# A change to a kernel

A Trainium2 kernel in Tile for eight cores. Each change is traced through the code before it is run; then its result is given, and at the end why.

## The inputs

From the reference program:

~~~python
D_MODEL = 1024
BATCH = 1
SEQ = 512
DEPTH = 2
POOL_WIDTH = 256
POOL_GROUPS = 4
POOL_GROUP_DIM = POOL_WIDTH // POOL_GROUPS
POOL_WINDOWS = (2, 4, 8, 16)
ATTN_HEADS = 4
ATTN_QK_DIM = 64
ATTN_V_DIM = 2 * ATTN_QK_DIM
ATTN_QK_WIDTH = ATTN_HEADS * 2 * ATTN_QK_DIM
ATTN_WIDTH = ATTN_HEADS * ATTN_V_DIM
Q_BLOCK = 128
LRU_WIDTH = 256
LRU_BLOCKS = 4
LRU_BLOCK_DIM = LRU_WIDTH // LRU_BLOCKS
LRU_CONV_WIDTH = 4
LRU_C = 8.0
LRU_DIRECTIONS = 2
N_BRANCH = 3
D_FF = 2816
NORM_EPS = 1e-6
SUBLN_EPS = 1e-5
IN_SPLITS = (POOL_WIDTH, ATTN_QK_WIDTH, ATTN_QK_WIDTH, ATTN_WIDTH, LRU_WIDTH, LRU_WIDTH, N_BRANCH * D_MODEL)
IN_WIDTH = 256 + 512 + 512 + 512 + 256 + 256 + 3 * 1024
kernel_name = "hybrid_pool_diffattn_rglru_encoder"
_first_inputs = setup_float32
_narrow_inputs = setup_float32
~~~

The reference program's inputs, by name, type and shape, before any split over the cores:

~~~text
x: bfloat16 [1, 512, 1024]
ffn1_norm: bfloat16 [2, 1024]
ffn1_w_in: bfloat16 [2, 1024, 5632]
ffn1_w_out: bfloat16 [2, 2816, 1024]
mix_norm: bfloat16 [2, 1024]
w_in: bfloat16 [2, 1024, 5376]
pool_w: bfloat16 [2, 4, 64, 64]
pool_scale: bfloat16 [2, 256]
attn_lambda: bfloat16 [2, 4, 64]
attn_subln: bfloat16 [2, 128]
lru_conv_w: bfloat16 [2, 4, 256]
lru_conv_b: bfloat16 [2, 256]
lru_w_a: bfloat16 [2, 2, 4, 64, 64]
lru_b_a: bfloat16 [2, 2, 256]
lru_w_x: bfloat16 [2, 2, 4, 64, 64]
lru_b_x: bfloat16 [2, 2, 256]
lru_lambda: bfloat16 [2, 2, 256]
w_branch_pool: bfloat16 [2, 256, 1024]
w_branch_attn: bfloat16 [2, 512, 1024]
w_branch_lru: bfloat16 [2, 256, 1024]
merge_bias: bfloat16 [2, 3, 1024]
w_out: bfloat16 [2, 1024, 1024]
ffn2_norm: bfloat16 [2, 1024]
ffn2_w_in: bfloat16 [2, 1024, 5632]
ffn2_w_out: bfloat16 [2, 2816, 1024]
final_norm: bfloat16 [1024]
~~~

## The kernel

This version passes the check below. Parts that the changes do not touch are left out, as marked.

~~~python
import math
import numpy as np
import concourse.bass as bass
from concourse import mybir
AF = mybir.ActivationFunctionType
OP = mybir.AluOpType
AX = mybir.AxisListType
BF = mybir.dt.bfloat16
F32 = mybir.dt.float32
I32 = mybir.dt.int32
GROUPS = [list(range(8))]
ALL8 = ("core_a", "core_b", "hbm")
PAIR4 = ("core_a", "core_b")
D, S, F, L = 1024, 512, 2816, 2
# ... lines 15 to 33 left out
def _consts():
# ... lines 35 to 49 left out
    sel = np.zeros((2, 64, 128), np.float32)
# ... lines 51 to 56 left out
    ident = np.eye(128, dtype=np.float32)
    fold = np.zeros((64, 32), np.float32)
    for i in range(32):
        fold[i, i] = 0.5
        fold[32 + i, i] = 0.5
    qm = np.zeros((2, 128, 2), np.float32)
# ... lines 63 to 65 left out
def kernel(tc, ins, outs):
# ... lines 67 to 72 left out
    sel_d = nc.inline_tensor(sel_np.astype(ml_dtypes.bfloat16), name="conv_sel")
    ident_d = nc.inline_tensor(ident_np.astype(ml_dtypes.bfloat16), name="ident_c")
    fold_d = nc.inline_tensor(fold_np.astype(ml_dtypes.bfloat16), name="fold_c")
    qm_d = nc.inline_tensor(qm_np, name="query_mask")
    pid = nc.sync.snap(nc.sync.partition_id())
    hid = nc.sync.snap(pid // 2)
    par = nc.sync.snap(pid % 2)
# ... lines 80 to 88 left out
    ):
        def pst(shape=(128, 512), dt=F32, name="ps"):
            return pp.tile(list(shape), dt, name=name, tag="ps")
        def dma(o, i, eng=None):
            return (eng or nc.sync).dma_start(out=o, in_=i)
        def gated(anchor, fns):
            for k, fn in enumerate(fns):
                r = fn()
                if k == 0 and anchor is not None:
                    tc.add_manual_dep(
                        r.ins, anchor.ins.name,
                        mybir.DependencyInfo(mybir.DependencyClass.Sync, mybir.DependencyReason.DATA),
                        reason="paced load")
# ... lines 102 to 116 left out
        def mix_loads(l):
# ... lines 118 to 135 left out
            gate = [lambda b=b: dma(wg[:, :, b, :], w[:, :, bass.ds(pid * 128 + 2304 + 1024 * b, 128)])
                    for b in range(3)]
            branch = [lambda h=h: dma(bl[64 * h + 32:64 * h + 64],
                                      ins["w_branch_lru"][l].rearrange("(t p) d -> p t d", p=32))
                      for h in range(2)]
            branch.append(lambda: dma(ba[:], ins["w_branch_attn"][l].rearrange("(t p) d -> p t d", p=128)))
            branch.append(lambda: dma(wom[:], ins["w_out"][l]))
            return proj, gate, branch
        xrow = wp.tile([64, D], BF, name="xrow")
        for h in range(2):
            dma(xrow[32 * h:32 * h + 32, :], ins["x"][0, bass.ds(pid * 32 + 256 * h, 32), :])
        ident = wp.tile([128, 128], BF, name="ident")
        dma(ident[:], ident_d[:, :], nc.scalar)
        gr = wp.tile([16, 128], BF, name="gr")
        gr2 = wp.tile([40, 128], BF, name="gr2")
        dma(gr[0:16], ins["ffn1_norm"].rearrange("l (t p) -> (l t) p", p=128), nc.scalar)
        ones = wp.tile([128, 128], BF, name="ones")
        nc.vector.memset(ones[:], 1.0 / D)
        pr = wp.tile([32, 128], BF, name="pr")
        nc.vector.memset(pr[:], 0.0)
        epst = wp.tile([128, 1], F32, name="epst")
        nc.vector.memset(epst[:], 1e-5)
        epsn = wp.tile([128, 1], F32, name="epsn")
        nc.vector.memset(epsn[:], 1e-6)
        dmy = wp.tile([128, 1], F32, name="dmy")
        lamr = wp.tile([64, 2], BF, name="lamr")
        with nc.allow_non_contiguous_dma(reason="one column a layer"):
            dma(lamr[:], ins["lru_lambda"].rearrange("l a b -> (a b) l"), nc.scalar)
        al = wp.tile([128, 2, 4, 64], BF, name="al")
# ... lines 165 to 195 stand in the diff
            lambda: dma(bias[:], bias_d[bass.ds(pid, 1)].rearrange("o p t s -> (o p) t s")),
            lambda: dma(band[:], band_d[bass.ds(hid, 1)].rearrange("o p t s -> (o p) t s")),
        ]
        def newton_rsqrt(v, n, tag, iters=2):
            y = ap.tile([128, n], F32, name=f"ny{tag}", tag=f"ny{tag}")
            t = ap.tile([128, n], F32, name=f"nt{tag}", tag=f"nt{tag}")
            nc.vector.tensor_scalar(y[:].bitcast(I32), v.bitcast(I32), -0.5, float(0x5F3759DF),
                                    op0=OP.mult, op1=OP.add)
            yield
            for _ in range(iters):
                nc.vector.tensor_tensor(t[:], y[:], y[:], op=OP.mult)
                yield
                nc.vector.scalar_tensor_tensor(t[:], t[:], -0.5, v, op0=OP.mult, op1=OP.mult)
                yield
                nc.vector.scalar_tensor_tensor(y[:], t[:], 1.5, y[:], op0=OP.add, op1=OP.mult)
                yield
            return y
        GOFF = {("f1", 0): 0, ("f1", 1): 8, ("mx", 0): 16, ("mx", 1): 24, ("f2", 0): 32, ("f2", 1): 40,
                ("fin", 0): 48}
        gains = wp.tile([128, 56], F32, name="gains")
        last = {}
# ... lines 217 to 230 left out
        def send_x(cc, s, gt, k, xg):
            inc = cc.remote_dma_broadcast_einops(gt[0][k][:], xg[:].rearrange("p t i -> p (t i)"),
                                                 remote_sem=cc.sems[s + k], repeat="R p f -> S p R f")
# ... lines 234 to 253 left out
        def send_p(cc, s, r, sa, k):
            inc = cc.remote_dma_broadcast_einops(r[k][:], sa[k][:].rearrange("p s t i -> p s (t i)"),
                                                 remote_sem=cc.sems[s + k], rearrange="R p S f -> S p R f")
# ... lines 257 to 267 left out
        def post(h, r, x, gkey, res, cc=None, s=0, gt=None, quick=False, closing=None):
# ... lines 269 to 330 left out
            else:
                send_r(cc, s, gt, y[:])
                res["g"] = G(gt)
            if ctx:
                ctx.__exit__(None, None, None)
            yield "R"
        def steps(*fns):
            for f in fns:
                f()
                yield
        def table(fn):
            nc.scalar.activation(dmy[:], epst[:], fn)
        def warm(n):
            ps = pst()
            for _ in range(n):
                nc.tensor.matmul(ps[:, :128], lhsT=ones[:], rhs=ones[:], start=True, stop=True)
        def until(gen, label):
            for v in gen:
                if v == label:
                    return
        def weave(p, q):
            live = [p, q]
            while live:
                for z in list(live):
                    try:
# ... lines 356 to 362 stand in the diff
                for t in range(8):
                    last["mm"] = nc.tensor.matmul(ps[:n, :256], lhsT=wi[:, t, u, o:o + n], rhs=g[t],
                                                  start=(t == 0), stop=(t == 7))
            def act(ft, n, pg, pu):
                gt = ap.tile([128, 256], F32, name="gt", tag="gt")
                nc.vector.tensor_tensor(gt[:n], pg[:n, :256], g.rs[:n], op=OP.mult)
                sg = ap.tile([128, 256], F32, name="sg", tag="sg")
                nc.scalar.activation(sg[:n], gt[:n], AF.Silu)
                ut = ap.tile([128, 256], F32, name="ut", tag="ut")
                nc.vector.tensor_tensor(ut[:n], pu[:n, :256], g.rs[:n], op=OP.mult)
                yield
                nc.vector.tensor_tensor(hT[:n, ft], sg[:n], ut[:n], op=OP.mult)
                yield
            p0 = pst(), pst()
            mm(p0[0], 0, 0, 128)
            mm(p0[1], 1, 0, 128)
            yield
            a0 = act(0, 128, *p0)
            next(a0)
            p1 = pst(), pst()
            mm(p1[0], 0, 128, 128)
            mm(p1[1], 1, 128, 128)
            yield
            run(a0)
            a1 = act(1, 128, *p1)
            next(a1)
            p2 = pst(), pst()
            mm(p2[0], 0, 256, 96)
            yield
# ... lines 392 to 398 stand in the diff
                for ft in range(2):
                    for dp in range(4):
                        for j in range(2):
                            dt = 2 * dp + j
# ... lines 403 to 408 stand in the diff
                        nc.tensor.matmul(po[dp][:, 256 * j:256 * j + 256],
                                         lhsT=wo[:96, 2, 128 * dt:128 * dt + 128], rhs=hT[:96, 2],
                                         start=False, stop=True, skip_group_check=True)
                    evac(sa, po[dp], dp, 0.5)
                    if dp % 2:
                        send_p(cc, 0, r, sa, dp // 2)
            res["r"] = r
            yield
        LAM0 = [0.8 - 0.6 * math.exp(-0.3 * l) for l in range(L)]
        P = {}
        PV = {}
        def prep_tables():
            t = [wp.tile([64, 2], F32, name=f"sp{i}") for i in range(8)]
            nc.vector.tensor_scalar(t[0][:], lamr[:], -1.0, None, op0=OP.mult)
            nc.vector.tensor_tensor(t[1][:], t[0][:], lamr[:], op=OP.min)
            nc.scalar.activation(t[2][:], t[1][:], AF.Exp)
            yield
            lpr = mp.tile([128, 4, 64], F32, name="lpr")
            sm = mp.tile([128, 4], F32, name="lsm")
# ... lines 428 to 430 left out
            nc.vector.tensor_scalar(t[3][:], t[2][:], 1.0, None, op0=OP.add)
            nc.vector.tensor_reduce(sm[:], lpr[:], axis=AX.X, op=OP.add)
            ex = wp.tile([128, 4], F32, name="lex")
            nc.scalar.activation(ex[:], sm[:], AF.Exp)
            nc.scalar.activation(t[4][:], t[3][:], AF.Ln)
            table(AF.Silu)
            PV.update(t=t, ex=ex)
            yield
        def prep_params():
            pt = pst((128, 32), BF, "pt")
            nc.tensor.transpose(pt[:], pr[:], ident[:32, :32])
            pv = wp.tile([128, 32], F32, name="pv")
# ... lines 443 to 449 stand in the diff
            for l in range(L):
                pq = mp.tile([64, 8, 96], BF, name=f"pwT{l}")
                nc.gpsimd.memset(pq[:, :, 32:64], 0.0)
                pwT.append(pq)
# ... lines 454 to 461 stand in the diff
            for l in range(L):
                pt2 = pst((64, 4, 64), BF, "pt2")
                for g in range(4):
                    nc.tensor.transpose(pt2[:, g], pw[:, l, g], ident[:64, :64])
# ... lines 466 to 516 stand in the diff
                    ps = pst()
                    for r in range(4):
                        nc.tensor.matmul(ps[0:96, 128 * r:128 * r + 128], lhsT=pwT[l][:, 4 * q + r, :],
                                         rhs=bps[l][:, 2 * q + r // 2], start=True, stop=True)
                    nc.scalar.activation(wpl[0:96, 4 * q:4 * q + 4],
                                         ps[0:96].rearrange("p (r d) -> p r d", r=4), AF.Copy)
                P[l] = dict(nlam=nlam[:, l:l + 1], sp=[sc[:, i, l:l + 1] for i in range(2)],
                            br=hb[0:64, 12 + l:13 + l], bi=hb[64:128, 12 + l:13 + l],
                            mb=[hb[:, 24 + 3 * l + b:25 + 3 * l + b] for b in range(3)],
                            sub=sub[:, l:l + 1], dg=dg[:, 4 * l:4 * l + 4], cb=cb[:, l:l + 1], wpl=wpl,
                            lw=lw[64:128, l].rearrange("p a b -> p (a b)"))
        def mixer(l, g0, x, r1, res, pace):
            w, p = W["mix", l], P[l]
            g = [g0, None]
            LX = mp.tile([64, 515], BF, name="LX")
            nc.gpsimd.memset(LX[:, 0:2], 0.0)
            nc.gpsimd.memset(LX[:, 514:515], 0.0)
            GL = mp.tile([128, 256], F32, name="GL")
            nc.gpsimd.memset(GL[:], 0.0)
            GG = mp.tile([128, 256], F32, name="GG")
            KT = mp.tile([128, S], BF, name="KT")
            QF = mp.tile([128, 256], BF, name="QF")
            PT = mp.tile([32, S], BF, name="PT")
            VP = mp.tile([128, 4, 160], BF, name="VP")
            TG = mp.tile([128, 3, S], F32, name="TG")
            XF = mp.tile([128, S], BF, name="XF")
            tr = mp.tile([64, S], F32, name="tr")
            ti = mp.tile([64, S], F32, name="ti")
# ... lines 545 to 550 stand in the diff
                    eng.scalar_tensor_tensor(o, i0, 1.0, i1, op0=OP.add, op1=OP.mult)
                else:
                    eng.tensor_scalar(o, i0, 1.0, None, op0=OP.add)
                    eng.tensor_tensor(o, o, i1, op=OP.mult)
            def proj(h, wt):
                ps = pst()
                for t in range(8):
                    last["mm"] = nc.tensor.matmul(ps[:, :256], lhsT=w[wt][:, t, :], rhs=g[h][t],
                                                  start=(t == 0), stop=(t == 7))
                return ps
            def mulr(h, o, ps, a=0, b=128, sc=None):
                if sc is None:
                    nc.vector.tensor_tensor(o, ps[a:b, :256], g[h].rs[a:b], op=OP.mult)
                else:
                    nc.vector.scalar_tensor_tensor(o, ps[a:b, :256], sc, g[h].rs[a:b], op0=OP.mult, op1=OP.mult)
            def lx_evac(h, ps):
                last["lx"] = nc.vector.tensor_tensor(LX[:, 2 + 256 * h:258 + 256 * h], ps[0:64, :256],
                                                     g[h].rs[0:64], op=OP.mult)
            def lp_evac(h, ps):
                mulr(h, GL[64 * h + 32:64 * h + 64, :], ps, 64, 96)
                mulr(h, PT[:, 256 * h:256 * h + 256], ps, 96, 128)
            def vt_evac(h, ps):
# ... lines 573 to 584 stand in the diff
                for t in range(8):
                    nc.tensor.matmul(ps[:, o:o + 256], lhsT=w["wg"][:, t, b, :], rhs=g[h][t],
                                     start=(t == 0), stop=(t == 7))
                return ps
            def gate_mul(h, b, ps, o=0):
                nc.vector.tensor_tensor(TG[:, b, 256 * h:256 * h + 256], ps[:, o:o + 256], g[h].rs, op=OP.mult)
            def gate_act(h, b):
                v = TG[:, b, 256 * h:256 * h + 256]
                nc.scalar.activation(v, v, AF.Tanh, bias=p["mb"][b], scale=0.5)
            U = mp.tile([128, 256], F32, name="gu")
            def gelu_a():
                nc.gpsimd.tensor_tensor(U[:], GL[:], GL[:], op=OP.mult)
                nc.gpsimd.tensor_scalar(U[:], U[:], 0.044715, 1.0, op0=OP.mult, op1=OP.add)
                nc.gpsimd.tensor_tensor(U[:], U[:], GL[:], op=OP.mult)
            def gelu_b():
                nc.scalar.activation(U[:], U[:], AF.Tanh, scale=math.sqrt(2.0 / math.pi))
                add1_mul(nc.gpsimd, GG[:], U[:], GL[:])
            COL = [(0, 255), (255, 512)]
            def conv(k):
                c0, c1 = COL[k]
                ps = pst()
                for j in range(4):
                    nc.tensor.matmul(ps[:, :c1 - c0], lhsT=p["dg"][:, j], rhs=LX[:, c0 + j:c1 + j],
                                     start=(j == 0), stop=(j == 3))
                nc.scalar.activation(XF[:, c0:c1], ps[:, :c1 - c0], AF.Identity, bias=p["cb"])
            def lru_gate(k):
                c0, c1 = COL[k]
                ps = pst()
                nc.tensor.matmul(ps[:, :c1 - c0], lhsT=p["lw"], rhs=XF[64:128, c0:c1], start=True, stop=True)
                nc.scalar.activation(tr[:, c0:c1], ps[0:64, :c1 - c0], AF.Tanh, bias=p["br"], scale=0.5)
                nc.scalar.activation(ti[:, c0:c1], ps[64:128, :c1 - c0], AF.Tanh, bias=p["bi"], scale=0.5)
                nc.scalar.activation(th[:, c0:c1], tr[:, c0:c1], AF.Tanh, bias=p["sp"][1], scale=p["sp"][1])
            def lru_a(k):
                c0, c1 = COL[k]
                nc.scalar.activation(aa[:, c0:c1], tr[:, c0:c1], AF.Exp, bias=p["sp"][0], scale=p["sp"][0])
            def lru_i(k, eng):
                c0, c1 = COL[k]
                add1_mul(eng, ti[:, c0:c1], ti[:, c0:c1], XF[0:64, c0:c1])
            def lru_y(k, eng):
# ... lines 624 to 632 stand in the diff
            def scan_f(k):
                c0, c1 = COL[k]
                nc.vector.tensor_tensor_scan(hs[0:32, c0:c1], aa[0:32, c0:c1], ti[0:32, c0:c1],
                                             0.0 if k == 0 else hs[0:32, c0 - 1:c0], op0=OP.mult, op1=OP.add)
            pres = {}
            po1 = post(1, r1, x[1], ("mx", l), pres)
            pl = proj(0, "wl")
            pace(0)
            lx_evac(0, pl)
            pk = proj(0, "wk")
            pq = proj(0, "wq")
            conv(0)
            until(po1, "A")
# ... lines 646 to 684 stand in the diff
                    ps = pst()
                    nc.tensor.matmul(ps[:], lhsT=QT[64 * m:64 * m + 64, 128 * qt:128 * qt + 128],
                                     rhs=KT[64 * m:64 * m + 64, :], start=True, stop=True)
                    pss[qt, m] = ps
# ... lines 689 to 692 left out
            pv_ = proj(1, "wv")
            def soft(qt, m):
                sc = pss[qt, m]
                mn = mp.tile([128, 1], F32, name=f"mn{qt}{m}")
                nc.vector.tensor_tensor_reduce(sc[:], sc[:], bias[:, qt], -1.0, 1e30, OP.add, OP.min, mn[:])
                e = mp.tile([128, S], BF, name=f"e{qt}{m}")
                su = mp.tile([128, 1], F32, name=f"su{qt}{m}")
                nc.scalar.activation(e[:], sc[:], AF.Exp, bias=mn[:], scale=-1.0, accum_out=su[:])
                Ex[qt, m] = e, su
            def diag(qt, m):
                e, su = Ex[qt, m]
                rc = mp.tile([128, 1], F32, name=f"rc{qt}{m}")
                nc.vector.reciprocal(rc[:], su[:])
                if m == 1:
                    nc.vector.tensor_tensor(rc[:], rc[:], p["nlam"], op=OP.mult)
                d = mp.tile([128, 128], BF, name=f"dgm{qt}{m}")
                nc.vector.tensor_scalar(d[:], ident[:], rc[:], None, op0=OP.mult)
                dgs[qt, m] = d
# ... lines 711 to 730 stand in the diff
                    for m in range(2):
                        nc.tensor.matmul(ps[:, 128 * kt:128 * kt + 128],
                                         lhsT=Ex[qt, m][0][:, 128 * kt:128 * kt + 128], rhs=dgs[qt, m][:],
                                         start=(m == 0), stop=(m == 1))
                wt = ap.tile([128, S], BF, name="wt", tag="wt")
                nc.scalar.activation(wt[:], ps[:], AF.Copy)
                return wt
            oa = mp.tile([128, 2, 128], BF, name="oa")
            vs = mp.tile([128, 2], F32, name="vs")
            pa = None
            drs = []
            def att_v(qt, wt):
                po = pst()
# ... lines 744 to 748 left out
                nc.scalar.activation(vs[:, qt:qt + 1], vs[:, qt:qt + 1], AF.Sqrt, bias=epst[:], scale=1.0 / 128)
                return po
            def att_n(qt, po):
                nc.vector.tensor_copy(oa[:, qt], po[:, :128])
                y = ap.tile([128, 1], F32, name="ry", tag="ry")
                nc.vector.reciprocal(y[:], vs[:, qt:qt + 1])
# ... lines 755 to 766 stand in the diff
            wt1 = att_t(1)
            po0 = att_v(0, wt0)
            pq = pst()
            for h in range(2):
                sts = (0, 1, 2) if h == 0 else (1, 2, 3)
                for i, st in enumerate(sts):
# ... lines 773 to 794 stand in the diff
            g10 = gate(1, 0)
            for k, (dst, sr) in ((1, (ata, AT)), (0, (bla, BL))):
                inc = cc.remote_dma_broadcast_einops(dst[:], sr[:], remote_sem=cc.sems[k],
                                                     repeat="R p f -> S p R f")
                cc.wait_inc(cc.sems[k], inc, acquire=[dst[:]])
            bctx.__exit__(None, None, None)
            pace(2)
            rr, sas = [rtiles(h) for h in range(2)], [srcs(h) for h in range(2)]
            actx = block([t[:] for r in rr for t in r], "c")
# ... lines 804 to 810 stand in the diff
            g12 = gate(1, 2)
            gate_mul(1, 1, g10, 256)
            gate_act(1, 1)
            gate_mul(1, 0, g10)
            gate_act(1, 0)
            gate_mul(1, 2, g12)
            gate_act(1, 2)
            ya = pst()
# ... lines 819 to 822 left out
            ys = [(pst(), pst()) for _ in range(2)]
            for R in range(8):
                for h in range(2):
                    a = 64 * h
                    nc.tensor.matmul(ys[h][0][:, :256], lhsT=p["wpl"][a:a + 32, R], rhs=bla[a:a + 32, R, :],
                                     start=(R == 0), stop=(R == 7))
                    nc.tensor.matmul(ys[h][1][:, :256], lhsT=w["bl"][a + 32:a + 64, R],
                                     rhs=bla[a + 32:a + 64, R, :], start=(R == 0), stop=(R == 7))
            mgs = [ap.tile([128, 3, 256], BF, name="mg", tag="mg") for _ in range(2)]
            def merge_a(h):
                nc.vector.scalar_tensor_tensor(mgs[h][:, 0], TG[:, 1, 256 * h:256 * h + 256], 1.0,
                                               ya[:, 256 * h:256 * h + 256], op0=OP.add, op1=OP.mult)
# ... lines 835 to 854 left out
            q0 = [wom(0, dp) for dp in range(2)]
# ... lines 856 to 863 left out
            res["r"] = rr
        def run(f):
            for _ in f:
                pass
# ... lines 868 to 870 left out
        with block([o for gt in gts for o in outs_of(gt)], "b") as cc:
            pgt = pst((128, 16), BF, "pgt")
            nc.tensor.transpose(pgt[:], gr[0:16], ident[:16, :16])
            nc.vector.tensor_copy(gains[:, 0:16], pgt[:])
            next(pt1)
            pxt = pst((128, 8, 64), BF, "pxt")
            for t in range(8):
                nc.tensor.transpose(pxt[:, t, :], xrow[:, 128 * t:128 * t + 128], ident[:64, :64])
            sq = bp.tile([128, 8, 64], BF, name="sqi")
            for h in range(2):
                for k in range(2):
                    a, b = 4 * k, 4 * k + 4
                    xg = bp.tile([128, 4, 32], BF, name=f"xg{h}{k}", tag=f"xg{h}{k}")
                    last["xg"] = nc.vector.tensor_tensor(xg[:], pxt[:, a:b, 32 * h:32 * h + 32],
                                                         gain_bc(("f1", 0), a, b), op=OP.mult)
# ... lines 886 to 891 stand in the diff
            next(pt1)
            v = ap.tile([128, 64], F32, name="vi")
            nc.vector.tensor_scalar(v[:], ss[:], 1e-6, None, op0=OP.add)
            ng = newton_rsqrt(v[:], 64, "ni")
            try:
                while True:
                    next(ng)
            except StopIteration as e:
                y = e.value
            for h in range(2):
                send_r(cc, 3 * h, gts[h], y[:, 32 * h:32 * h + 32])
# ... lines 903 to 921 stand in the diff
        for l in range(L):
# ... lines 923 to 929 stand in the diff
                r0 = unit(0, g[0], "ffn1", l, pend)
# ... lines 931 to 938 stand in the diff
                    if l == 0:
                        gated(last["mm"], mix[0][1][2:] + const_loads[:1])
                    else:
                        gated(last["mm"], mix[1][2])
                if k == 1:
                    if l == 0:
                        gated(last["lx"], mix[0][2] + ffn_loads("ffn2", 0))
                    else:
                        gated(last["lx"], ffn_loads("ffn2", 1))
            mres = {}
            mixer(l, g[0], x, r1, mres, pace)
            x[1] = mres["x1"]
            q0, q1 = {}, {}
# ... lines 952 to 954 left out
            a = post(0, mres["r"][0], x[0], ("f2", l), q0, cc, 0, gts[0])
            b = post(1, mres["r"][1], x[1], ("f2", l), q1, cc, 3, gts[1], closing=pair)
            until(a, "A")
            until(a, "B")
            warm(10)
            until(a, "S")
            until(a, "R")
            until(b, "B")
            x[0], g[0] = q0["x"], q0["g"]
            if not last_l:
# ... lines 965 to 971 stand in the diff
            q0, q1 = {}, {}
            nk = ("fin", 0) if last_l else ("f1", l + 1)
            r1 = unit(1, g[1], "ffn2", l, post(0, r0, x[0], nk, q0))
            x[0], g[0] = q0["x"], q0.get("g")
            if not last_l:
                gated(last["evac"], mix[1][0])
            pres = q1
            pend = post(1, r1, x[1], nk, q1, quick=last_l)
            if last_l:
                table(AF.Sqrt)
        def finish(h, xn):
            po = pst((128, 2, 128), BF, "po")
            for q in range(4):
                for t in range(2):
                    nc.tensor.transpose(po[32 * q:32 * q + 32, t, :], xn[:, 2 * q + t, :], ident[:],
                                        tile_position=(0, 32 * q))
            ob = mp.tile([128, 256], BF, name=f"ob{h}")
            nc.vector.tensor_copy(ob[:], po[:].rearrange("p t i -> p (t i)"))
            og = mp.tile([128, 8, 256], BF, name=f"og{h}", tag=("bla", "ata")[h])
            exchange(og[:], ob[:], f"s{h}", repeat="R p f -> S p R f")
# ... lines 992 to 995 left out
        finish(0, q0["xn"])
        run(pend)
        finish(1, q1["xn"])
~~~

## The check

Each version is built for the chip and then run in the instruction-level simulator with its race detector on. The run must end, and the outputs must be finite and agree with the reference within bounds. A version can fail by a data race, a semaphore race, a deadlock, NaN or inf, wrong values, a read of memory that it has not written, or a refusal by the build. The simulator fills memory that was never written with NaN and refuses most reads of bytes that still belong to an earlier tile. Tile gives a tile its slot at its first write; tiles of one tag take their slots in the order in which the code first writes them, while other ready work may be reordered; a deadlock over slots is found when the kernel is built. The race detector takes semaphore waits and drains, with what follows from them, as order. Queue order serves between TensorE's matmuls and transposes, except in the row-tile case below; on another engine it does not order a compute instruction's write after an earlier compute instruction's read, whatever the distance. It also counts as data races, when nothing orders them, two engines on one PSUM bank and 32-partition quadrant, reads included; two matmuls from different row tiles of one tiling mode into one bank and quadrant; and two Pool instructions in which different Q7 cores both read or both write the same 16 partitions, the cores being counted from each operand's start partition. A wait on an engine's compute instruction covers its earlier compute instructions. Most reads of SBUF or PSUM bytes last written under another tensor's name are refused, padding included.

## Change 1, to the kernel above

~~~diff
--- before.py
+++ after.py
@@ -165,31 +165,32 @@
         dma(al[:], ins["attn_lambda"][:, :, :].unsqueeze(0).to_broadcast([128, 2, 4, 64]), nc.scalar)
         fw = ffn_loads("ffn1", 0)
         gated(None, fw[:4])
-        dma(pr[0:2], ins["attn_subln"][:, :])
-        dma(pr[2:10, 0:64], ins["lru_conv_w"].rearrange("l j c -> (l j) c"))
-        dma(pr[10:12, 0:64], ins["lru_conv_b"][:, :])
-        dma(pr[12:14, 0:64], ins["lru_b_a"].rearrange("l a b -> l (a b)"))
-        dma(pr[12:14, 64:128], ins["lru_b_x"].rearrange("l a b -> l (a b)"))
-        dma(pr[16:24, 0:64], ins["pool_scale"].rearrange("l (g c) -> (l g) c", g=4))
-        dma(pr[24:30], ins["merge_bias"].rearrange("l b d -> (l b) d"))
         sel = wp.tile([64, 128], BF, name="sel")
         pw = wp.tile([64, 2, 4, 64], BF, name="pw")
         lw = wp.tile([128, 2, 4, 32], BF, name="lw")
         bpr = wp.tile([64, 2, 4, 128], BF, name="bpr")
-        for l in range(L):
-            dma(pw[:, l], ins["pool_w"][l].rearrange("g c d -> c g d"))
-            dma(bpr[:, l], ins["w_branch_pool"][l].rearrange("(g c) d -> c g d", g=4))
-        dma(gr2[0:16], ins["mix_norm"].rearrange("l (t p) -> (l t) p", p=128))
-        dma(gr2[16:32], ins["ffn2_norm"].rearrange("l (t p) -> (l t) p", p=128))
-        dma(gr2[32:40], ins["final_norm"].rearrange("(t p) -> t p", p=128))
-        dma(sel[:], sel_d[bass.ds(par, 1)].rearrange("o c d -> (o c) d"))
         qm = wp.tile([128, 2], F32, name="qm")
-        dma(qm[:], qm_d[bass.ds(par, 1)].rearrange("o p t -> (o p) t"))
         fold = wp.tile([64, 32], BF, name="fold")
-        dma(fold[:], fold_d[:, :])
-        for l in range(L):
-            dma(lw[64:128, l, 0:2, :], ins["lru_w_a"][l, :, 0].rearrange("d c e -> c d e"))
-            dma(lw[64:128, l, 2:4, :], ins["lru_w_x"][l, :, 0].rearrange("d c e -> c d e"))
+        def small_loads():
+            dma(pr[0:2], ins["attn_subln"][:, :])
+            dma(pr[2:10, 0:64], ins["lru_conv_w"].rearrange("l j c -> (l j) c"))
+            dma(pr[10:12, 0:64], ins["lru_conv_b"][:, :])
+            dma(pr[12:14, 0:64], ins["lru_b_a"].rearrange("l a b -> l (a b)"))
+            dma(pr[12:14, 64:128], ins["lru_b_x"].rearrange("l a b -> l (a b)"))
+            dma(pr[16:24, 0:64], ins["pool_scale"].rearrange("l (g c) -> (l g) c", g=4))
+            dma(pr[24:30], ins["merge_bias"].rearrange("l b d -> (l b) d"))
+            for l in range(L):
+                dma(pw[:, l], ins["pool_w"][l].rearrange("g c d -> c g d"))
+                dma(bpr[:, l], ins["w_branch_pool"][l].rearrange("(g c) d -> c g d", g=4))
+            dma(gr2[0:16], ins["mix_norm"].rearrange("l (t p) -> (l t) p", p=128))
+            dma(gr2[16:32], ins["ffn2_norm"].rearrange("l (t p) -> (l t) p", p=128))
+            dma(gr2[32:40], ins["final_norm"].rearrange("(t p) -> t p", p=128))
+            dma(sel[:], sel_d[bass.ds(par, 1)].rearrange("o c d -> (o c) d"))
+            dma(qm[:], qm_d[bass.ds(par, 1)].rearrange("o p t -> (o p) t"))
+            dma(fold[:], fold_d[:, :])
+            for l in range(L):
+                dma(lw[64:128, l, 0:2, :], ins["lru_w_a"][l, :, 0].rearrange("d c e -> c d e"))
+                dma(lw[64:128, l, 2:4, :], ins["lru_w_x"][l, :, 0].rearrange("d c e -> c d e"))
         bias = wp.tile([128, 2, S], mybir.dt.float16, name="bias")
         band = wp.tile([128, 4, S], BF, name="band")
         const_loads = [
@@ -356,7 +357,7 @@
                         next(z)
                     except StopIteration:
                         live.remove(z)
-        def ffn(h, g, key, l, res):
+        def ffn(h, g, key, l, res, mid=None):
             wi, wo = W[key, l]
             hT = ap.tile([128, 3, 256], BF, name=f"hT{h}", tag=f"hT{h}")
             def mm(ps, u, o, n):
@@ -392,7 +393,11 @@
             run(a1)
             mm(p2[1], 1, 256, 96)
             yield
-            run(act(2, 96, *p2))
+            a2 = act(2, 96, *p2)
+            next(a2)
+            yield
+            run(a2)
+            yield
             r, sa = rtiles(h), srcs(h)
             with block([t[:] for t in r], f"s{h}") as cc:
                 po = [pst() for _ in range(4)]
@@ -403,6 +408,8 @@
                             nc.tensor.matmul(po[dp][:, 256 * j:256 * j + 256],
                                              lhsT=wo[:, ft, 128 * dt:128 * dt + 128], rhs=hT[:, ft],
                                              start=(ft == 0 and j == 0), stop=False, skip_group_check=True)
+                if mid:
+                    mid()
                 for dp in range(4):
                     for j in range(2):
                         dt = 2 * dp + j
@@ -443,7 +450,12 @@
             nc.vector.tensor_copy(pv[:], pt[:])
             pvb = wp.tile([128, 2], BF, name="pvb")
             nc.vector.tensor_copy(pvb[:], pt[:, 10:12])
-            PV.update(pv=pv, pvb=pvb)
+            PV.update(pv=pv)
+            pc = pst()
+            nc.tensor.matmul(pc[:, 0:2], lhsT=sel[:], rhs=pvb[0:64, :], start=True, stop=True)
+            cb = wp.tile([128, 2], F32, name="cb")
+            nc.vector.tensor_copy(cb[:], pc[:, 0:2])
+            PV["cb"] = cb
             dg = wp.tile([64, 8, 128], BF, name="dg")
             bps = [mp.tile([64, 4, 128], BF, name=f"bps{l}") for l in range(L)]
             pwT = []
@@ -454,8 +466,37 @@
                 for j in range(4 * l, 4 * l + 4):
                     nc.gpsimd.tensor_scalar(dg[:, j], sel[:], pv[0:64, 2 + j:3 + j], None, op0=OP.mult)
             PV.update(dg=dg, bps=bps, pwT=pwT)
-        def prep_pe():
-            pv, pwT, bps = PV["pv"], PV["pwT"], PV["bps"]
+        def prep_rest():
+            t, ex, pv, pwT, bps, dg, cb = (PV[k] for k in ("t", "ex", "pv", "pwT", "bps", "dg", "cb"))
+            hb = wp.tile([128, 32], F32, name="hb")
+            nc.vector.tensor_scalar(hb[:], pv[:], 0.5, None, op0=OP.mult)
+            for l in range(L):
+                for g in range(4):
+                    c = 16 + 4 * l + g
+                    nc.vector.tensor_scalar(bps[l][:, g], bpr[:, l, g], pv[0:64, c:c + 1], None, op0=OP.mult)
+            sub = wp.tile([128, 2], F32, name="sub")
+            for l in range(L):
+                nc.vector.tensor_scalar(sub[:, l:l + 1], pv[:, l:l + 1], 1.0 - LAM0[l], None, op0=OP.mult)
+            nlam = wp.tile([128, 2], F32, name="nlam")
+            for l in range(L):
+                nc.vector.tensor_tensor(nlam[:, l:l + 1], ex[:, 2 * l + 1:2 * l + 2], ex[:, 2 * l:2 * l + 1],
+                                        op=OP.subtract)
+            for l in range(L):
+                nc.vector.tensor_scalar(nlam[:, l:l + 1], nlam[:, l:l + 1], -LAM0[l], None, op0=OP.add)
+            nc.vector.tensor_scalar(t[5][:], t[3][:], -1.0, None, op0=OP.add)
+            nc.vector.tensor_scalar(t[6][:], t[5][:], 1e-30, None, op0=OP.max)
+            nc.vector.tensor_scalar(t[7][:], t[5][:], 0.0, None, op0=OP.is_equal)
+            nc.vector.reciprocal(t[6][:], t[6][:])
+            nc.vector.tensor_tensor(t[7][:], t[7][:], t[2][:], op=OP.mult)
+            nc.vector.tensor_tensor(t[6][:], t[6][:], t[2][:], op=OP.mult)
+            nc.vector.tensor_scalar(t[0][:], t[0][:], 0.0, None, op0=OP.max)
+            nc.vector.tensor_tensor(t[4][:], t[4][:], t[6][:], op=OP.mult)
+            nc.vector.tensor_tensor(t[4][:], t[4][:], t[7][:], op=OP.max)
+            nc.vector.tensor_tensor(t[4][:], t[4][:], t[0][:], op=OP.add)
+            sc = wp.tile([64, 2, 2], F32, name="spc")
+            for i, k in enumerate((-4.0, 4.0)):
+                nc.vector.tensor_scalar(sc[:, i], t[4][:], k, None, op0=OP.mult)
+            PV.update(hb=hb, sub=sub, nlam=nlam, sc=sc)
             pg2 = pst((128, 40), BF, "pgt2")
             nc.tensor.transpose(pg2[:], gr2[:], ident[:40, :40])
             nc.vector.tensor_copy(gains[:, 16:56], pg2[:])
@@ -466,51 +507,12 @@
                 v = pt2[:].rearrange("p g (c i) -> p (g c) i", c=2)
                 nc.scalar.activation(pwT[l][:, :, 0:32], v, AF.Copy)
                 nc.scalar.activation(pwT[l][:, :, 64:96], v, AF.Copy)
-            pc = pst()
-            nc.tensor.matmul(pc[:, 0:2], lhsT=sel[:], rhs=PV["pvb"][0:64, :], start=True, stop=True)
-            cb = wp.tile([128, 2], F32, name="cb")
-            nc.vector.tensor_copy(cb[:], pc[:, 0:2])
-            PV["cb"] = cb
-        def prep_rest():
-            t, ex, pv, pwT, bps, dg, cb = (PV[k] for k in ("t", "ex", "pv", "pwT", "bps", "dg", "cb"))
-            hb = wp.tile([128, 32], F32, name="hb")
-            nc.vector.tensor_scalar(hb[:], pv[:], 0.5, None, op0=OP.mult)
-            for l in range(L):
-                for g in range(4):
-                    c = 16 + 4 * l + g
-                    nc.vector.tensor_scalar(bps[l][:, g], bpr[:, l, g], pv[0:64, c:c + 1], None, op0=OP.mult)
-            yield
-            sub = wp.tile([128, 2], F32, name="sub")
-            for l in range(L):
-                nc.vector.tensor_scalar(sub[:, l:l + 1], pv[:, l:l + 1], 1.0 - LAM0[l], None, op0=OP.mult)
-            nlam = wp.tile([128, 2], F32, name="nlam")
-            for l in range(L):
-                nc.vector.tensor_tensor(nlam[:, l:l + 1], ex[:, 2 * l + 1:2 * l + 2], ex[:, 2 * l:2 * l + 1],
-                                        op=OP.subtract)
-            yield
-            for l in range(L):
-                nc.vector.tensor_scalar(nlam[:, l:l + 1], nlam[:, l:l + 1], -LAM0[l], None, op0=OP.add)
-            nc.vector.tensor_scalar(t[5][:], t[3][:], -1.0, None, op0=OP.add)
-            yield
-            nc.vector.tensor_scalar(t[6][:], t[5][:], 1e-30, None, op0=OP.max)
-            nc.vector.tensor_scalar(t[7][:], t[5][:], 0.0, None, op0=OP.is_equal)
-            yield
-            nc.vector.reciprocal(t[6][:], t[6][:])
-            nc.vector.tensor_tensor(t[7][:], t[7][:], t[2][:], op=OP.mult)
-            yield
-            nc.vector.tensor_tensor(t[6][:], t[6][:], t[2][:], op=OP.mult)
-            nc.vector.tensor_scalar(t[0][:], t[0][:], 0.0, None, op0=OP.max)
-            yield
-            nc.vector.tensor_tensor(t[4][:], t[4][:], t[6][:], op=OP.mult)
-            yield
-            nc.vector.tensor_tensor(t[4][:], t[4][:], t[7][:], op=OP.max)
-            yield
-            nc.vector.tensor_tensor(t[4][:], t[4][:], t[0][:], op=OP.add)
-            yield
-            sc = wp.tile([64, 2, 2], F32, name="spc")
-            for i, k in enumerate((-4.0, 4.0)):
-                nc.vector.tensor_scalar(sc[:, i], t[4][:], k, None, op0=OP.mult)
-            yield
+        def prep_mid():
+            prep_params()
+            prep_rest()
+        def prep_pe():
+            pwT, bps, hb, sub, nlam, sc, dg, cb = (
+                PV[k] for k in ("pwT", "bps", "hb", "sub", "nlam", "sc", "dg", "cb"))
             for l in range(L):
                 wpl = wp.tile([128, 8, 128], BF, name=f"wpl{l}")
                 for q in range(2):
@@ -545,6 +547,7 @@
             aa = mp.tile([64, S], F32, name="aa")
             th = mp.tile([64, S], F32, name="lth")
             hs = mp.tile([64, S], BF, name="hs")
+            SQ = mp.tile([64, 256], F32, name="SQ")
             BL = mp.tile([128, 256], BF, name="BL")
             def add1_mul(eng, o, i0, i1):
                 if eng is nc.vector:
@@ -573,12 +576,16 @@
                 vt = ap.tile([128, 256], BF, name="vt", tag="vt")
                 mulr(h, vt[:], ps)
                 return vt
-            def vp_build(h, vt):
-                pv = pst((128, 2, 160), BF, "pvt")
+            def vp_mm(h, vt, pool, pv=None):
+                pv = pv or pst((128, 2, 160), BF, "pvt")
                 for st in range(2):
-                    nc.tensor.transpose(pv[:, st, 0:128], vt[:, 128 * st:128 * st + 128], ident[:])
-                    nc.tensor.transpose(pv[:, st, 128:160], PT[:, 256 * h + 128 * st:256 * h + 128 * st + 128],
-                                        ident[:32, :32])
+                    if pool:
+                        nc.tensor.transpose(pv[:, st, 128:160],
+                                            PT[:, 256 * h + 128 * st:256 * h + 128 * st + 128], ident[:32, :32])
+                    else:
+                        nc.tensor.transpose(pv[:, st, 0:128], vt[:, 128 * st:128 * st + 128], ident[:])
+                return pv
+            def vp_copy(h, pv):
                 nc.vector.tensor_copy(VP[:, 2 * h:2 * h + 2], pv[:])
             def gate(h, b, ps=None, o=0):
                 ps = ps or pst()
@@ -624,9 +631,22 @@
                 c0, c1 = COL[k]
                 eng.tensor_tensor(tr[:, c0:c1], aa[:, c0:c1], aa[:, c0:c1], op=OP.mult)
                 add1_mul(eng, tr[:, c0:c1], tr[:, c0:c1], th[:, c0:c1])
-            def lru_sq(k):
-                c0, c1 = COL[k]
+            def lru_sq():
+                c0, c1 = COL[1]
                 nc.scalar.activation(th[:, c0:c1], tr[:, c0:c1], AF.Sqrt, scale=0.25)
+            def lru_sq_pool():
+                c0, c1 = COL[0]
+                v = tr[:, c0:c1]
+                y, t = th[:, c0:c1], SQ[:, c0:c1]
+                nc.gpsimd.tensor_scalar(v, v, 1e-30, None, op0=OP.max)
+                nc.gpsimd.tensor_scalar(y.bitcast(I32), v.bitcast(I32), -0.5, float(0x5F3759DF),
+                                        op0=OP.mult, op1=OP.add)
+                for m in (1.0, 0.5):
+                    nc.gpsimd.tensor_tensor(t, y, y, op=OP.mult)
+                    nc.gpsimd.tensor_tensor(t, t, v, op=OP.mult)
+                    nc.gpsimd.tensor_scalar(t, t, -0.5 * m, 1.5 * m, op0=OP.mult, op1=OP.add)
+                    nc.gpsimd.tensor_tensor(y, y, t, op=OP.mult)
+                nc.gpsimd.tensor_tensor(y, y, v, op=OP.mult)
             def lru_u(k, eng):
                 c0, c1 = COL[k]
                 eng.tensor_tensor(ti[:, c0:c1], ti[:, c0:c1], th[:, c0:c1], op=OP.mult)
@@ -646,39 +666,41 @@
             mulr(0, KT[:, 0:256], pk)
             pv_ = proj(0, "wv")
             until(po1, "B")
+            nc.vector.scalar_tensor_tensor(QF[:], pq[:, :256], qm[:, 0:1], g[0].rs, op0=OP.mult, op1=OP.mult)
+            vt = vt_evac(0, pv_)
             lru_gate(0)
             table(AF.Exp)
             lru_a(0)
             until(po1, "S")
+            vp0 = vp_mm(0, vt, False)
             g00 = gate(0, 0)
-            table(AF.Sqrt)
             until(po1, "R")
             res["x1"] = pres["x"]
             g[1] = pres["g"]
-            lru_y(0, nc.vector)
-            lru_sq(0)
-            table(AF.Exp)
-            vt = vt_evac(0, pv_)
-            nc.vector.scalar_tensor_tensor(QF[:], pq[:, :256], qm[:, 0:1], g[0].rs, op0=OP.mult, op1=OP.mult)
-            lru_i(0, nc.gpsimd)
-            lru_u(0, nc.gpsimd)
+            mulr(0, PT[:, 0:256], pl, 96, 128)
+            mulr(0, GL[32:64, :], pl, 64, 96)
+            gate_mul(0, 0, g00)
+            gate_act(0, 0)
             bla = mp.tile([128, 8, 256], BF, name="bla", tag="bla")
             ata = mp.tile([128, 8, 256], BF, name="ata", tag="ata")
             bctx = block([bla[:], ata[:]], "b")
             cc = bctx.__enter__()
             pl1 = proj(1, "wl")
+            vp_mm(0, vt, True, vp0)
             pk = proj(1, "wk")
             lx_evac(1, pl1)
             pace(1)
             pq = proj(1, "wq")
             mulr(1, KT[:, 256:512], pk)
-            mulr(0, GL[32:64, :], pl, 64, 96)
+            conv(1)
             mulr(1, GL[96:128, :], pl1, 64, 96)
-            conv(1)
+            mulr(1, PT[:, 256:512], pl1, 96, 128)
+            lru_y(0, nc.vector)
             QT = mp.tile([128, 256], BF, name="QT")
             nc.vector.scalar_tensor_tensor(QT[:], pq[:, :256], qm[:, 1:2], g[1].rs, op0=OP.mult, op1=OP.mult)
             nc.vector.tensor_tensor(QT[:], QT[:], QF[:], op=OP.add)
             gelu_a()
+            lru_i(0, nc.gpsimd)
             Ex, dgs, pss = {}, {}, {}
             def score(qt):
                 for m in range(2):
@@ -711,20 +733,17 @@
             soft(0, 0)
             soft(0, 1)
             gelu_b()
+            lru_sq_pool()
+            lru_u(0, nc.gpsimd)
             soft(1, 0)
             soft(1, 1)
             lru_y(1, nc.vector)
             table(AF.Sqrt)
-            lru_sq(1)
-            mulr(0, PT[:, 0:256], pl, 96, 128)
-            mulr(1, PT[:, 256:512], pl1, 96, 128)
-            vp_build(0, vt)
-            vt1 = vt_evac(1, pv_)
+            lru_sq()
             diag(0, 0)
             diag(0, 1)
-            gate_mul(0, 0, g00)
-            g01 = gate(0, 1)
-            gate(0, 2, g01, 256)
+            vp_copy(0, vp0)
+            vt1 = vt_evac(1, pv_)
             def att_t(qt):
                 ps = pst()
                 for kt in range(4):
@@ -755,12 +774,14 @@
                 dr = ap.tile([128, 128], BF, name="dr", tag="dr")
                 nc.vector.tensor_scalar(dr[:], ident[:], y[:], None, op0=OP.mult)
                 drs.append(dr)
+            g01 = gate(0, 1)
             wt0 = att_t(0)
-            vp_build(1, vt1)
             lru_i(1, nc.vector)
             diag(1, 0)
             diag(1, 1)
-            scan_f(0)
+            vp1 = vp_mm(1, vt1, False)
+            vp_mm(1, vt1, True, vp1)
+            vp_copy(1, vp1)
             lru_u(1, nc.vector)
             nc.vector.tensor_tensor_scan(hs[32:64, ::-1], aa[32:64, ::-1], ti[32:64, ::-1], 0.0,
                                          op0=OP.mult, op1=OP.add)
@@ -773,22 +794,24 @@
                     nc.tensor.matmul(pq[64 * h:64 * h + 32, :256], lhsT=VP[:, st, 128:160],
                                      rhs=band[:, st, 256 * h:256 * h + 256], start=(i == 0), stop=(i == 2))
             po1_ = att_v(1, wt1)
+            gate(0, 2, g01, 256)
+            att_n(0, po0)
+            att_n(1, po1_)
             for h in range(2):
                 nc.scalar.activation(BL[64 * h:64 * h + 32, :], pq[64 * h:64 * h + 32, :256], AF.Copy)
-            table(AF.Silu)
-            att_n(0, po0)
-            scan_f(1)
-            plr = pst()
-            for h in range(2):
-                nc.tensor.matmul(plr[64 * h + 32:64 * h + 64, :256], lhsT=fold[:],
-                                 rhs=hs[:, 256 * h:256 * h + 256], start=True, stop=True)
-            att_n(1, po1_)
             AT = mp.tile([128, 256], BF, name="AT")
             pa = pst()
             for qt in range(2):
                 nc.tensor.matmul(pa[:, 128 * qt:128 * qt + 128], lhsT=oa[:, qt], rhs=drs[qt][:],
                                  start=True, stop=True)
             nc.scalar.activation(AT[:], pa[:, :256], AF.Copy, scale=p["sub"])
+            table(AF.Silu)
+            scan_f(0)
+            scan_f(1)
+            plr = pst()
+            for h in range(2):
+                nc.tensor.matmul(plr[64 * h + 32:64 * h + 64, :256], lhsT=fold[:],
+                                 rhs=hs[:, 256 * h:256 * h + 256], start=True, stop=True)
             for h in range(2):
                 a, b = 64 * h + 32, 64 * h + 64
                 nc.vector.tensor_tensor(BL[a:b, :], plr[a:b, :256], GG[a:b, :], op=OP.mult)
@@ -804,7 +827,6 @@
             cc = actx.__enter__()
             gate_mul(0, 1, g01)
             gate_act(0, 1)
-            gate_act(0, 0)
             gate_mul(0, 2, g01, 256)
             gate_act(0, 2)
             gate(1, 1, g10, 256)
@@ -886,6 +908,7 @@
                     send_x(cc, 3 * h, gts[h], k, xg)
             nc.scalar.activation(sq[:], pxt[:], AF.Square)
             gated(last["xg"], fw[4:])
+            small_loads()
             warm(16)
             ss = sum_sq(sq)
             warm(16)
@@ -903,19 +926,24 @@
                 xt = ap.tile([128, 8, 32], F32, name=f"x{h}", tag=f"x{h}")
                 nc.vector.tensor_copy(xt[:], pxt[:, :, 32 * h:32 * h + 32])
                 x[h], g[h] = xt, G(gts[h])
-        def unit(h, g, key, l, pend=None, hooks=(), labels=("A", "B", "S", "R"), extra=None):
+        def unit(h, g, key, l, pend=None, hooks=(), labels=("A", "B", "S", None), mid=None):
             res = {}
-            f = ffn(h, g, key, l, res)
+            f = ffn(h, g, key, l, res, mid)
             hooks = list(hooks)
             for lab in labels:
                 next(f)
                 if hooks:
                     hooks.pop(0)()
-                if pend:
-                    if extra and lab == "R":
-                        weave(pend, extra)
-                    else:
-                        until(pend, lab)
+                if pend and lab:
+                    until(pend, lab)
+            if pend:
+                for _ in range(3):
+                    next(pend, None)
+                next(f)
+                for _ in range(3):
+                    next(pend, None)
+                next(f)
+                run(pend)
             run(f)
             return res["r"]
         mix = {0: mix_loads(0)}
@@ -923,7 +951,7 @@
             last_l = l + 1 == L
             if l == 0:
                 r0 = unit(0, g[0], "ffn1", 0, None,
-                          [lambda: gated(last["mm"], mix[0][0] + const_loads[1:]), prep_params])
+                          [lambda: gated(last["mm"], mix[0][0] + const_loads[1:])], mid=prep_mid)
                 prep_pe()
                 gated(last["evac"], mix[0][1][:2])
             else:
@@ -931,8 +959,7 @@
                 x[1], g[1] = pres["x"], pres["g"]
                 gated(last["evac"], mix[1][1])
             q0 = {}
-            r1 = unit(1, g[1], "ffn1", l, post(0, r0, x[0], ("mx", l), q0),
-                      extra=prep_rest() if l == 0 else None)
+            r1 = unit(1, g[1], "ffn1", l, post(0, r0, x[0], ("mx", l), q0))
             x[0], g[0] = q0["x"], q0["g"]
             def pace(k, l=l):
                 if k == 0:
@@ -965,7 +992,7 @@
                 loads = ffn_loads("ffn1", 1)
                 gated(last["xg"], loads[:3])
                 mix[1] = mix_loads(1)
-            r0 = unit(0, g[0], "ffn2", l, b, labels=("S", "R"))
+            r0 = unit(0, g[0], "ffn2", l, b, labels=("S", "R", None, None))
             x[1], g[1] = q1["x"], q1["g"]
             if not last_l:
                 gated(last["evac"], loads[3:])
~~~

### Trace

**Step 1. Hunks in order.**
- Small loads move into `small_loads()`, called after `gated(last["xg"], fw[4:])`. Targets: `pr`, `gr2`, `pw`, `bpr`, `lw`, `sel`, `qm`, `fold`.
- `ffn` gains `mid`, splits `act(2, ...)` over two more yields, and calls `mid()` with `po` half accumulated.
- `prep_params` takes over `pc`/`cb`. `prep_rest` loses its yields and gains the `pg2`/`pt2` transposes. `prep_pe` now holds only `wpl` and `P[l]`.
- The mixer gets `SQ` [64,256] F32. `vp_build` becomes `vp_mm` plus `vp_copy`. `lru_sq(0)` becomes Pool code.
- Mixer order: `QF`, `vt`, `PT`, `GL`, `gate_mul(0,0)` go earlier; `lru_y(0)`, `lru_i(0)`, `scan_f(0)` go later; `g01` is split.
- `unit` gets a new stepping scheme. Callers pass `mid=prep_mid` or four labels.

**Step 2. Does anything read a small load before its DMA is written in the code?** Ahead of the call, the printed code uses `gr[0:16]`, `ident`, `xrow` and `gain_bc(("f1", 0), ...)`. `gains[:, 0:16]` comes from `gr`, which is loaded on the scalar queue. `prep_tables` reads `lamr`, and `al` keeps its early load. `gr2`, `sel`, `pw`, `bpr` and `pr` first meet a reader in `prep_mid`; `qm`, `lw` and `fold` in the mixer. `pr` is cleared by `nc.vector.memset(pr[:], 0.0)` first, so rows 14–15 and 30–31 hold zeros. `gr2` rows 0:16, 16:32 and 32:40 cover all 40.

Can the sync queue lock? `fw[4:]` waits for `xg`, which needs `pxt` (from `xrow`, issued earlier on sync) and `gains` (`gr`, scalar queue). None of these stands behind the new loads.

**Step 3. Generator counts in `ffn` and `unit`.** Yields of `ffn`: 1 after p0, 2 after p1, 3 after `p2[0]`, 4 after `p2[1]`, 5 after `next(a2)`, 6 after `run(a2)`, 7 after `res["r"] = r`. `act` yields after `ut` and again after `hT`, so `next(a2)` stops before the `hT` write and `run(a2)` performs it.

Without `pend`, four `next(f)` then `run(f)` pass 5, 6, 7. With `pend`, the labels take four, the two bare `next(f)` reach 6, `run(pend)` finishes, and only `run(f)` enters `with block(..., f"s{h}")`. Thus a block opened inside `post` has exited (`ctx.__exit__` precedes `yield "R"`) before the ffn block opens. `next(pend, None)` tolerates an exhausted generator.

For `labels=("S", "R", None, None)`: trip 1 runs `b` to S, trip 2 to R, trips 3 and 4 skip `until`. After R the printed body of `post` has nothing, so the remaining `next(pend, None)` calls are harmless. `res["g"]` is set before R, so the callers' `q0["g"]` and `pres["g"]` exist.

**Step 4. `prep_mid` inside the ffn block: names and banks.** `prep_rest` now has no `yield`, so the plain call runs its body. It unpacks `t` and `ex` (from `prep_tables`, whose second part runs on a `next(pt1)` in the first block), `pv`, `pwT`, `bps`, `dg`, and `cb`, stored by `PV["cb"] = cb`. `prep_pe` unpacks `hb`, `sub`, `nlam`, `sc` from `PV.update(hb=hb, sub=sub, nlam=nlam, sc=sc)`. `pvb` is now local and used locally.

Do the middle halves of `pwT` and the scaled `bps` exist before `wpl` reads them? The memset of columns 32:64 and the copies into 0:32 and 64:96 precede `prep_pe`; all four `g` of `bps` are written in `prep_rest`.

PSUM: the four `po` tiles are first written before `mid()`. The eight banks leave at most four. `pt`, `pc`, `pg2`, `pt2`, `pt2` are each evacuated by VectorE or ScalarE without needing `po` to close, so slots recycle. The number of `ps` buffers is on a line left out.

Could a `start=True` in `mid` clear `po`'s bits? The PSUM page of the Trainium skill confines the clear to the output's own 2 KiB bank and quadrants, and live tiles have separate banks. The later `start=False` matmuls therefore still add.

**Step 5. `vp0` held open for a long time.** `vp_mm(0, vt, False)` writes columns 0:128 of each `st`. `vp_mm(0, vt, True, vp0)` writes 128:160 after `mulr(0, PT[:, 0:256], pl, 96, 128)`. `vp_copy` then reads all 2×160 columns: 640 bytes, one bank, every column written. A bf16 transpose overwrites, and clearing bits leaves data. The column starts 0, 128, 160, 288 have even counts, so every pair is an aligned word.

Slots while it is open: `pl` and `g00` are drained before the scores, and `pl1`, `pk`, `pq`, conv's tile all have readers before them. Then `pss` holds four, `pv_` one, `vp0` one, and a further short-lived tile may sit in the omitted lines: seven. The release of `vp0` needs `PT` and a VectorE copy, neither of which reads a PSUM tile allocated later. Previously `pl`, `g00` and `pl1` were held there, so pressure falls.

**Step 6. Later banks.** `g01`, the `wt0` tile, `vp1`, the `wt1` tile, `po0`, `pq`, `po1_` make seven if none drains early. `vp1` is drained by `vp_copy(1, vp1)` before `wt1`. `gate(0, 2, g01, 256)` starts a second group in the same bank only after group 1 closed with t=7. Its clear touches bits, not the 256 finished columns. `gate_mul(0, 1, g01)` and `gate_mul(0, 2, g01, 256)` come after. `plr` and `pa` merely swap order, and `pa` has `drs` from both `att_n` calls.

`VP[:, 0:2]` and `VP[:, 2:4]` are both written before `att_v(0, wt0)`.

**Step 7. Pool square root, by hand.** `COL[0]` is (0, 255); `SQ[:, 0:255]` fits 256 columns. `lru_y(0, nc.vector)` leaves `tr = (1+a²)·th`. Pool clamps `tr`, then overwrites `th` with the seed, after its last reader. First trip m=1: `t = 1.5 − 0.5·v·y²`, `y = y·t`. Second trip m=0.5: `t = 0.75 − 0.25·v·y²`, so y is half the inverse root. The last product gives `0.5·sqrt(v)`, which matches `AF.Sqrt, scale=0.25`.

The seed at v=1e-30: bits about 2.29e8, so 1.597e9 − 1.14e8, positive and inside int32. The fp32 rounding of the magic number costs about 128 units, harmless. Error falls from 3.4% to about 0.2% to about 5e-6; `y²` near 1e30 does not overflow.

Are the operands legal? All are SBUF, four-byte, starting at partition 0, so each Q7 core works on the same 16 partitions for reads and writes. The GPSIMD page of the Trainium skill warns about reads across cores; there are none here. Repeated writes of `t` and `y` are tile accesses, tracked as dependencies.

**Step 8. Recurrence order.** `lru_i(0, nc.gpsimd)` precedes `lru_u(0, nc.gpsimd)`. `lru_sq()` covers columns 255:512, before `lru_u(1, nc.vector)`. The backward scan then sees all 512 columns of `ti`. `scan_f(0)` precedes `scan_f(1)`, whose seed is `hs[0:32, 254:255]`, and `fold` reads afterwards. `gelu_a` follows both `GL` writes. `gate_act(0, 0)` occurs once now, its later call being removed.

**Step 9. Space.** `SQ` adds 1 KiB per partition per buffer. The total cannot be formed from the printed lines.

**Step 10. Weighing.** No step leaves an open fault. The riskiest access is the long-open `vp0`, closed by `vp_copy(0, vp0)`, which reads nothing allocated behind it. Residual risk lies in SBUF space for `SQ` and in the unseen parts of `post`. The forecast is that the version will pass.

Verdict before the run: it passes the check (chance of passing: 83 in 100).

### Result

The version passed the check.

## Why change 1 passed

A near version produced NaN or inf:

~~~text
concourse.bass_interp.WorkerFailure: Worker process crashed during simulation: 1 (exit code 1), 2 (exit code 1), 3 (exit code 1), 4 (exit code 1), 5 (exit code 1), 6 (exit code 1), 7 (exit code 1), 8 (exit code 1)
Worker 1 raised bass_rust.NonfiniteError: SQ_726 has 70 nonfinite elements, 0.428921568627451%
(The other workers' errors are in this exception's `raised`, and on stderr.)
~~~

From that version to this one:

~~~diff
--- before.py
+++ after.py
@@ -639,4 +639,5 @@
                 v = tr[:, c0:c1]
                 y, t = th[:, c0:c1], SQ[:, c0:c1]
+                nc.gpsimd.tensor_scalar(v, v, 1e-30, None, op0=OP.max)
                 nc.gpsimd.tensor_scalar(y.bitcast(I32), v.bitcast(I32), -0.5, float(0x5F3759DF),
                                         op0=OP.mult, op1=OP.add)
~~~

`lru_sq_pool()` replaces a ScalarE `AF.Sqrt`, which needs no reciprocal root, with a Newton inverse square root on Pool. The weak input is `v` at or near 0: `tr` holds `(1 + aa*aa)*th`, and `th` is 0 when the recurrence's rate vanishes.

By hand for `v` = 0, as the near version would run it: the seed's bits are `0x5F3759DF` as fp32 rounds it, `0x5F375A00`, about 1.32e19. Trip one has `t` = 1.74e38, times 0, so `t` = 1.5 and `y` is about 1.98e19. Trip two squares that to about 3.93e38, above the fp32 maximum of 3.40e38, so `t`, which is `SQ`, becomes inf; inf times 0 is then NaN.

The message fits: 70 of 64 × 255 = 16320 elements is 0.4289%, and it names `SQ`. The clamp alters only values below 1e-30, and it alone removed the fault, so those elements held less than that. Whether each was exactly zero is not shown; the message prints no `v`.

The only differing line, `nc.gpsimd.tensor_scalar(v, v, 1e-30, None, op0=OP.max)`, bounds `y*y` near 1e30, and a zero comes out as about 5e-16. The deciding rule, fp32 overflow in the iteration, follows from the code; the message confirms where. In the kernel before the change, `AF.Sqrt` took such inputs directly.

The trace in hindsight. The forecast was right. Step 7 decided it: it worked the clamped value through the seed and noted that "`y²` near 1e30 does not overflow". It did not work `v` = 0 without the clamp, and step 10 ranked the long-open `vp0` as riskier.

Step 7 is false in "The fp32 rounding of the magic number costs about 128 units": 1597463007 rounds to 1597463040, 33 units away; 128 is the spacing there.

Step 5's tile count and step 9's space rested partly on left-out lines, as did step 4's number of `ps` buffers. The pass settles those doubts for the build and simulator: the slots do not lock and `SQ` fits.

To carry over. When a hardware square root is replaced by a bit-trick seed and Newton steps, run the iteration by hand at input 0, where the estimate grows by 1.5 a step and its square can overflow fp32. Check that a clamp bounds the input before the seed is taken.
